# A change to a kernel

A Trainium2 kernel in raw Bass. Each change is traced through the code before it is run; then its result is given, and at the end why.

## The inputs

From the reference program:

~~~python
D_MODEL = 2048
BATCH = 1
SEQ = 1024
DEPTH = 1
CHUNK = 64
N_MEM = 256
EPS = 1e-6
ROPE_THETA = 10000.0
A_HEADS = 16
A_KV_HEADS = 2
A_GROUP = A_HEADS // A_KV_HEADS
A_HEAD_DIM = 64
A_WINDOW = 128
A_WIN_CHUNKS = A_WINDOW // CHUNK
A_WIDTH = A_HEADS * A_HEAD_DIM
B_HEADS = 4
B_NOPE = 128
B_ROPE = 64
B_V = 128
B_Q_RANK = 512
B_KV_RANK = 256
B_WIDTH = B_HEADS * B_V
Q_BLOCK = 128
M_HEADS = 4
M_HEAD_DIM = 128
M_WIDTH = M_HEADS * M_HEAD_DIM
MIX_WIDTH = A_WIDTH + B_WIDTH + M_WIDTH
IN_SPLITS = (A_WIDTH, A_KV_HEADS * A_HEAD_DIM, A_KV_HEADS * A_HEAD_DIM, A_WIDTH,
             B_Q_RANK, B_KV_RANK, B_ROPE, B_WIDTH,
             M_WIDTH, M_WIDTH)
IN_WIDTH = sum(IN_SPLITS)
kernel_name = 'hybrid_swa_mla_memxattn_gated_layer'
_drawn_inputs = setup_inputs
def setup_inputs(seed: int = 0) -> dict:
    key = jax.random.key(seed)
    ks = jax.random.split(key, 24)
    def nrm(k, shape, scale):
        return jax.random.normal(k, shape, dtype=jnp.float32) * scale
    def gain(k, shape):
        return 1.0 + 0.02 * jax.random.normal(k, shape, dtype=jnp.float32)
    x = nrm(ks[0], (BATCH, SEQ, D_MODEL), 1.0)
    mem = nrm(ks[1], (BATCH, N_MEM, D_MODEL), 1.0)
    offset = jax.random.randint(ks[2], (BATCH, 1), 0, 16, dtype=jnp.int32) * CHUNK
    positions = (offset + jnp.arange(SEQ, dtype=jnp.int32)[None, :]).astype(jnp.int32)
    return {
        'x': x,
        'mem': mem,
        'positions': positions,
        'g_in': gain(ks[3], (DEPTH, D_MODEL)),
        'w_in': nrm(ks[4], (DEPTH, D_MODEL, IN_WIDTH), D_MODEL ** -0.5),
        'a_g_q': gain(ks[5], (DEPTH, A_HEAD_DIM)),
        'a_g_k': gain(ks[6], (DEPTH, A_HEAD_DIM)),
        'a_sinks': nrm(ks[7], (DEPTH, A_HEADS), 0.5),
        'b_g_cq': gain(ks[8], (DEPTH, B_Q_RANK)),
        'b_w_q_up': nrm(ks[9], (DEPTH, B_Q_RANK, B_HEADS * (B_NOPE + B_ROPE)), B_Q_RANK ** -0.5),
        'b_g_ckv': gain(ks[10], (DEPTH, B_KV_RANK)),
        'b_w_kv_up': nrm(ks[11], (DEPTH, B_KV_RANK, B_HEADS * (B_NOPE + B_V)), B_KV_RANK ** -0.5),
        'b_g_q_nope': gain(ks[12], (DEPTH, B_NOPE)),
        'b_g_q_rope': gain(ks[13], (DEPTH, B_ROPE)),
        'b_g_k_nope': gain(ks[14], (DEPTH, B_NOPE)),
        'b_g_k_rope': gain(ks[15], (DEPTH, B_ROPE)),
        'm_g_mem': gain(ks[16], (DEPTH, D_MODEL)),
        'm_w_kv': nrm(ks[17], (DEPTH, D_MODEL, 2 * M_WIDTH), D_MODEL ** -0.5),
        'm_g_q': gain(ks[18], (DEPTH, M_HEAD_DIM)),
        'm_g_k': gain(ks[19], (DEPTH, M_HEAD_DIM)),
        'w_o': nrm(ks[20], (DEPTH, MIX_WIDTH, D_MODEL), MIX_WIDTH ** -0.5),
    }
def setup_inputs(seed=0):
    import zlib
    import numpy as np
    out = dict(_drawn_inputs(seed))
    spreads = {}
    factors = {'g_in': 8.0,
     'a_g_q': 8.0,
     'a_g_k': 8.0,
     'a_sinks': 8.0,
     'b_g_cq': 8.0,
     'b_g_ckv': 8.0,
     'b_g_q_nope': 8.0,
     'b_g_q_rope': 8.0,
     'b_g_k_nope': 8.0,
     'b_g_k_rope': 8.0,
     'm_g_mem': 8.0,
     'm_g_q': 8.0,
     'm_g_k': 8.0}
    for name, (base, spread) in spreads.items():
        noise = np.random.default_rng([zlib.crc32(name.encode()), seed]).standard_normal(out[name].shape)
        drawn = base * np.exp(spread * noise) if base else spread * noise
        out[name] = __import__('jax').numpy.asarray(drawn.astype(out[name].dtype))
    for name, factor in factors.items():
        out[name] = (out[name] * factor).astype(out[name].dtype)
    return out
~~~

## The kernel

This version passes the check below. Parts that the changes do not touch are left out, as marked.

~~~python
from contextlib import ExitStack
import concourse.bass as bass
import numpy as np
from concourse import mybir
F32 = mybir.dt.float32
F32R = mybir.dt.float32r
I32 = mybir.dt.int32
ALU = mybir.AluOpType
ACT = mybir.ActivationFunctionType
X = mybir.AxisListType.X
P = 128
D = 2048
SEQ = 1024
KT = D // P
# ... lines 15 to 21 left out
BH, BN, BR, BV = 4, 128, 64, 128
# ... lines 23 to 29 left out
TWO_PI = 2 * float(np.pi)
# ... lines 31 to 33 left out
_C2 = float(np.round((TWO_PI - _C1) * 2.0 ** 20) / 2.0 ** 20)
# ... lines 35 to 37 left out
CPG = KT // 2
CH_KR = NGROUP * CPG
CH_GATE = CH_KR + 2
NGV = 6
CH_MEM = CH_GATE + NGV * CPG
CH_OUT = CH_MEM + 2 * CPG
NCH = CH_OUT - NGV * CPG
NG = 4
GORDER = ((4, 5, 6, 0, 1, 2, 3, 7),) + (tuple(range(CPG)),) * (NGV - 1)
BUILDS = (("sums", 0), ("sums", 1), ("sums", 2), ("turn", 0), ("turn", 1), ("turn", 2), ("sums", 3), ("turn", 3))
NPAIR = KT // 2
OPV = NPAIR // 2
NCOL = D // (2 * P)
NVISIT = 2 * NCOL
NOUT = NVISIT * OPV
ZRING, HRING = 3, 2
# ... lines 54 to 59 stand in the diff
    if isinstance(value, int) and value <= 0:
        return
    e.wait_ge(sem, value)
class Steps:
    def __init__(self, engine, sem):
        self.engine, self.sem, self.n = engine, sem, 0
    def did(self, ins):
        ins.then_inc(self.sem, 1)
        self.n = self.n + 1
    def settle(self):
        self.engine.wait_ge(self.sem, self.n)
def pipelined(engine, n, body, steps=(), tail=2):
    before = [s.n for s in steps]
# ... lines 73 to 78 left out
    for last in range(n - tail, n):
        for s, b, k in zip(steps, before, per):
            s.n = b + last * k
        body(last)
def below(c, n):
    return c < n if isinstance(c, int) else True
def layer(nc, io):
    with ExitStack() as ctx:
# ... lines 87 to 100 left out
        def small(name, shape, dt=F32):
            size = int(np.prod(shape[1:])) * 4
            return at(name, shape, dt, region((size + 31) // 32 * 32))
        def inside(start, size):
            where = [start]
            def place(name, shape, dt=F32):
                t = at(name, shape, dt, where[0])
                where[0] += int(np.prod(shape[1:])) * 4
# ... lines 109 to 130 left out
        S = at("S", [P, 8, HALF], F32, RS)
# ... lines 132 to 153 left out
        ends = np.cumsum([n for _, n in row_names])
# ... lines 155 to 163 left out
        stack = small("stack", [P, BR])
# ... lines 165 to 174 left out
        nothing = small("nothing", [P, 1])
# ... lines 176 to 241 left out
        left_first = [at(f"left_first{u}", [P, 4, HALF], F32R, left_at[u][0]) for u in range(NPAIR)]
        left_second = [at(f"left_second{u}", [P, 3, HALF], F32R, left_at[u][1]) for u in range(NPAIR)]
        left_sum = [at(f"left_sum{u}", [P, 3, HALF], F32, left_at[u][2]) if u != 6 else None for u in range(NPAIR)]
        left_sumlo = [at(f"left_sumlo{u}", [P, 3, HALF], F32R, left_at[u][2]) if u != 6 else None for u in range(NPAIR)]
# ... lines 246 to 251 left out
        z = [at(f"z{i}", [P, 7, P], F32, z_at[i]) for i in range(ZRING)]
        z_lo = [at(f"z_lo{i}", [P, 7, P], F32R, z_at[i]) for i in range(ZRING)]
        zh_at = (R0 + 61440, RT + 8192)
        z_hi = [at(f"z_hi{i}", [P, 7, P], F32R, zh_at[i]) for i in range(HRING)]
        xq = at("xq", [P, 4, HALF], F32, small_at + 7680)
        part_a = at("part_a", [P, HALF], F32, small_at + 15872)
        part_b = at("part_b", [P, HALF], F32, small_at + 17920)
        assert small_at + 19968 <= nc.sbuf_usable_end
        ps = ctx.enter_context(nc.psum_tensor("ps", [P, 8, HALF], F32))
        def scratch(name, shape):
            return nc.dram_tensor(name, shape, F32, kind="Internal").ap()
# ... lines 263 to 272 left out
        w_loaded = [sem(f"w_loaded{i}") for i in range(RAW)]
        hi_ready, lo_ready, w_used = sem("hi_ready"), sem("lo_ready"), sem("w_used")
# ... lines 275 to 290 left out
        summed, p1_kept, drained = sem("summed"), sem("p1_kept"), sem("drained")
# ... lines 292 to 319 left out
        o_summed, o_drained = sem("o_summed"), sem("o_drained")
        x_added = sem("x_added")
        xq_moved = [sem(f"xq_moved{i}") for i in range(4)]
# ... lines 323 to 327 left out
        MEM_BANKS = ((P7, P6), (P3, P4))
        WARM = 19
        G_FREE = {P6: 1, P5: 2, P7: 3, P2: 4, P3: 5, P4: 6, PLAIN: 7}
# ... lines 331 to 343 left out
            return 8 + 4 * v + q
        def gate_stores(q, v):
            return 16 * (2 + v)
        def z_landed(c):
            return 16 * (len(range(c % ZRING, CH_OUT, RAW)) + c // ZRING + 1)
        def xq_in(visit):
# ... lines 350 to 359 stand in the diff
        def qr_steps(t):
            return t + min(t, SPLIT_TILES)
        @block.sync
        def _(sp):
            def load_w(n, slot, first=False, src=None):
                if not first:
                    sp.wait_ge(hi_ready, n - (RAW - 1))
                    sp.wait_ge(lo_ready, n - (RAW - 1))
                sp.dma_start(w_raw[:, slot, :], io["w"][n if src is None else src]).then_inc(w_loaded[slot], 16)
            def load_late(n):
                if n - RAW < CH_GATE:
                    sp.wait_ge(hi_ready, n - (RAW - 1))
                    sp.wait_ge(lo_ready, n - (RAW - 1))
                else:
                    sp.wait_ge(w_used, n - (RAW - 1))
                if is_gate(n):
                    v, i = gate_unit(n)
                    sp.dma_start(w_raw[:, n % RAW, 0:HALF], io["w_gate"][v * CPG + GORDER[v][i]]
                                 ).then_inc(w_loaded[n % RAW], 16)
                else:
                    sp.dma_start(w_raw[:, n % RAW, :], io["w"][n - NGV * CPG]).then_inc(w_loaded[n % RAW], 16)
            def load_x(k2):
                sp.dma_start(x_raw[:, 2 * k2:2 * k2 + 2, :],
                             io["xT"][2 * k2:2 * k2 + 2].rearrange("k p s -> p k s")).then_inc(x_loaded[k2], 16)
            sp.dma_start(w_raw[:, 0, 0:HALF], io["w"][0, :, 0:HALF]).then_inc(w0_loaded, 16)
            for half in range(2):
                tok = slice(half * HALF, (half + 1) * HALF)
                sp.dma_start(x_raw[:, 0, tok], io["xT"][0, :, tok]).then_inc(x0_loaded[half], 16)
            sp.dma_start(w_raw[:, 0, HALF:], io["w"][0, :, HALF:]).then_inc(w_loaded[0], 16)
            sp.dma_start(x_raw[:, 1, :], io["xT"][1]).then_inc(x_loaded[0], 16)
# ... lines 390 to 409 left out
            for n in range(CH_MEM + RAW, CH_OUT):
                load_w(n, n % RAW, src=n - NGV * CPG)
            sp.wait_ge(w_used, CH_MEM)
# ... lines 413 to 417 left out
            sp.wait_ge(w_used, CH_OUT)
# ... lines 419 to 445 left out
                sp.dma_start(c_q[:, par, :], mq_s[bass.ds(t * P, P), :]).then_inc(M.q_loaded[par], 16)
            sp.wait_ge(A.turned, NCHUNK)
            for t in range(6):
                load_mq(t, t % 2)
            sp.wait_ge(B.p_turned, len(BSTEPS))
            def load_z(c):
# ... lines 452 to 467 stand in the diff
            for t in range(6, TT):
                load_mq(t, t % 2)
# ... lines 470 to 482 stand in the diff
        def _(pool):
            steps = Steps(pool, pool_sem)
            g = nc.gpsimd
            steps.did(g.memset(ident[:], 0.0))
            steps.settle()
            g.affine_select(out=ident[:], in_=ident[:], compare_op=ALU.not_equal, fill=1.0, base=0,
# ... lines 489 to 491 left out
            pool.dma_start(row_gains[:], io["rows"].to_broadcast([P, row_gains.shape[-1]])).then_inc(consts_loaded, 16)
            pool.dma_start(late_gains[:], io["late"].to_broadcast([P, late_gains.shape[-1]])).then_inc(consts_loaded, 16)
            pool.dma_start(posi[:], io["positions"]).then_inc(consts_loaded, 16)
            for o in range(2):
                pool.dma_start(sinks[64 * o:64 * o + 64, :], io["sinks"][o:o + 1, :].to_broadcast([64, AJ])
# ... lines 497 to 505 left out
            for t in range(TT):
                wait(pool, nat_summed, t - 3)
                pool.dma_start(x_nat[:, t % 4, :], io["x"][t * P:(t + 1) * P, :]).then_inc(pool_loaded[t % 4], 16)
            pool.wait_ge(nat_summed, TT)
            steps.did(g.tensor_scalar(rs_col[:], rs_col[:], 1.0 / D, EPS, ALU.mult, ALU.add))
# ... lines 511 to 531 left out
            for v in range(NGV - 1):
                store_visit(v)
            last = CH_MEM - CPG
            pool.wait_ge(w_used, last + 2)
            for q in range(4):
                pool.dma_start(mem_raw[:, 4 * q:4 * q + 4, :], io["memT"][4 * q:4 * q + 4].rearrange("k p s -> p k s")
                               ).then_inc(pool_loaded[q], 16)
            pool.wait_ge(w_used, last + 4)
            pool.dma_start(m_nat[:], io["mem"].rearrange("t p n -> p t n")).then_inc(mem_nat_loaded, 16)
            pool.wait_ge(w_used, last + 5)
            pool.dma_start(uq_raw[:], io["w_q_up"].rearrange("k p n -> p k n")).then_inc(uq_loaded, 16)
            pool.wait_ge(w_used, last + 7)
            pool.dma_start(ukv_raw[:], io["w_kv_up"].rearrange("k p n -> p k n")).then_inc(ukv_loaded, 16)
            def last_times(q):
                i = gate_block(NGV - 1, q)
                pool.wait_ge(g_sig_ready, i + 1)
                g.tensor_tensor(gy[:, q, :], gy[:, q, :], g_sig[:, i % 2, :], ALU.mult).then_inc(g_done, 1)
                store_gate(i, q, 2 + 2 * NGV + q % 2, q // 2)
            root(8)
            pool.wait_ge(m_summed, 2)
            steps.did(g.tensor_scalar(ms_col[:], ms_col[:], 1.0 / D, EPS, ALU.mult, ALU.add))
# ... lines 553 to 564 left out
            for q in range(4):
                pool.wait_ge(g_stored[q], gate_stores(q, NGV))
# ... lines 567 to 577 left out
                wait(pool, M.gates_loaded, 16 * i)
                pool.wait_ge(B.gated, 3 * TT + 2 * i)
                tok = slice(2 * i * P, 2 * (i + 1) * P)
                pool.dma_start(mixed[:, AJ + BH + 2:KT, tok], gate_s[AJ + BH + 2:KT, :, tok].rearrange("j p s -> p j s")
                               ).then_inc(M.gates_loaded, 16)
            pool.wait_ge(B.p_turned, len(BSTEPS))
# ... lines 584 to 595 stand in the diff
        def _(act):
            a = nc.scalar
            act.dma_start(cols[:], io["cols"]).then_inc(g_loaded, 16)
            def high(n):
                if is_gate(n) and gate_pair(n) < NG:
                    act.wait_ge(z_made, gate_blocks_to(n))
                else:
                    act.wait_ge(w_loaded[n % RAW], 16 * (n // RAW + 1))
                if n >= CH_MEM:
                    act.wait_ge(w_used, n - 2)
                    a.activation(mw_hi[(n - CH_MEM) % 3][:], w_raw[:, n % RAW, :], ACT.Copy).then_inc(hi_ready, 1)
                    return
                wait(act, w_used, n - SPLIT + 1)
# ... lines 609 to 619 left out
            for c in range(CPG):
# ... lines 621 to 625 left out
                for k in X_TILES[c]:
                    if k == 0:
# ... lines 628 to 631 left out
                        act.wait_ge(w_loaded[0], 16)
# ... lines 633 to 639 left out
            def evacuate(group):
# ... lines 641 to 643 left out
                for t in range(TT):
                    if t < TT - 1:
                        act.wait_ge(acc_done, (TT - 1) * group + t + 1)
                    else:
                        act.wait_ge(w_used, CPG * (group + 1))
# ... lines 649 to 660 left out
            def sums_high(u):
                act.wait_ge(g_sums, BUILDS.index(("sums", u)) + 1)
# ... lines 663 to 668 left out
            def turn_high(u):
                act.wait_ge(g_sums, BUILDS.index(("turn", u)) + 1)
# ... lines 671 to 675 left out
            def keep_first(v):
                act.wait_ge(summed, 7 * v + 1)
                act.wait_ge(g_stored[0], gate_stores(0, v))
                a.activation(gy[:, 0, :], ps[:, P1, :], ACT.Copy).then_inc(p1_kept, 1)
# ... lines 680 to 698 left out
            act.wait_ge(w_used, CH_KR + 2)
            a.activation(kr_a[:], ps[:, 0:2, :].rearrange("p a n -> p (a n)"), ACT.Copy).then_inc(kr_raw, 1)
            for n in range(CH_GATE, CH_MEM):
# ... lines 702 to 713 left out
                if i == GORDER[v].index(NG - 1) + 1:
                    keep_first(v)
                if v == NGV - 1 and i >= 4:
                    memory_high(i - 4)
                if v == NGV - 1 and i == 6:
# ... lines 719 to 729 left out
            for c in range(1, CPG):
# ... lines 731 to 734 left out
                if c >= 6:
                    gate_sigmoid(gate_block(NGV - 1, c - 6))
# ... lines 737 to 749 left out
            for m in range(2):
# ... lines 751 to 754 left out
                for t in range(2):
                    act.wait_ge(mem_done, m + 1) if t == 0 else act.wait_ge(w_used, CH_MEM + CPG * (m + 1))
# ... lines 757 to 859 left out
            for step in range(TT):
                if step >= 1:
                    up_in(step)
                if step >= 2:
                    up_square(step - 2)
                if step >= 1:
                    up_out(step - 1)
                if step >= 3:
                    up_keep(step - 3)
                if step in (4, 5):
                    gate_sigmoid(gate_block(NGV - 1, step - 2))
# ... lines 871 to 884 left out
            def left_high(u, part):
                act.wait_ge(sums_made, u + 1)
                if part == 1 and u == 6:
                    for i in range(3):
                        ins = a.activation(left_second[u][:, i, :], left_s[u][i], ACT.Copy)
                    ins.then_inc(left_hi_made, 1)
                    return
                src, dst = (mixed[:, 2 * u:2 * u + 2, :], left_first[u][:]) if part == 0 else (left_sum[u][:], left_second[u][:])
                a.activation(flat(dst), flat(src), ACT.Copy).then_inc(left_hi_made, 1)
            def z_high(c):
                act.wait_ge(z_made, gate_blocks_to(CH_MEM - 1) + c + 1)
                act.wait_ge(w_used, CH_OUT + c - HRING + 1)
                a.activation(flat(z_hi[c % HRING][:]), flat(z[c % ZRING][:]), ACT.Copy).then_inc(hi_ready, 1)
# ... lines 898 to 904 left out
            for s in range(len(BSTEPS)):
# ... lines 906 to 915 left out
                if s in (14, 15):
                    left_high(0, s - 14)
                if s in (29, 30):
                    left_high(1, s - 29)
            def ahead(c):
                if c == 2:
                    act.wait_ge(B.pv, len(BSTEPS))
                if c in (2, 3):
                    left_high(2, c - 2)
                if c in (4, 5):
                    z_high(c - 4)
                if c in (6, 7):
                    left_high(3, c - 6)
# ... lines 929 to 932 left out
            for c in range(NOUT):
                visit = c // OPV
                if 2 <= c + 1 < NOUT:
                    z_high(c + 1)
                if c % OPV == OPV - 1:
                    act.wait_ge(o_summed, 6 * visit + 1)
                    wait(act, x_added, visit)
                    a.activation(part_a[:], ps[:, out_bank(visit, P1), :], ACT.Copy).then_inc(p1_kept, 1)
# ... lines 941 to 950 stand in the diff
            steps = Steps(dve, dve_sem)
            def do(ins):
                steps.did(ins)
                steps.settle()
            def low(n):
                dve.wait_ge(hi_ready, n + 1)
                if is_gate(n):
                    wide = gate_width(n)
                    v.tensor_tensor(w_rlo[:, n % RAW, 0:wide], w_raw[:, n % RAW, 0:wide],
                                    w_hi[:, n % SPLIT, 0:wide].bitcast(F32), ALU.subtract).then_inc(lo_ready, 1)
                    return
                if n >= CH_MEM:
                    v.tensor_tensor(mw_lo[(n - CH_MEM) % 3][:], w_raw[:, n % RAW, :],
                                    mw_hi[(n - CH_MEM) % 3][:].bitcast(F32), ALU.subtract).then_inc(lo_ready, 1)
                    return
                wait(dve, w_used, n - SPLIT + 1)
                v.tensor_tensor(w_lo[:, n % SPLIT, :], w_raw[:, n % RAW, :], w_hi[:, n % SPLIT, :].bitcast(F32),
                                ALU.subtract).then_inc(lo_ready, 1)
            dve.wait_ge(g_loaded, 16)
            for c in range(CPG):
# ... lines 971 to 976 left out
                for k in X_TILES[c]:
                    if k == 0:
# ... lines 979 to 985 left out
                        v.tensor_tensor(w_lo[:, 0, HALF:], w_raw[:, 0, HALF:], w_hi[:, 0, HALF:].bitcast(F32),
                                        ALU.subtract).then_inc(lo_ready, 1)
# ... lines 988 to 992 left out
            def angles():
# ... lines 994 to 1000 left out
                do(v.tensor_scalar(turns, turns, ROUND, None, ALU.add))
# ... lines 1002 to 1005 left out
                do(v.tensor_scalar(cos[:], sin[:], TWO_PI / 4, None, ALU.add))
# ... lines 1007 to 1010 left out
            def tables(gain):
                lo, hi = gain[:, 0:32], gain[:, 32:64]
                for k, (f, part) in enumerate(((cos, lo), (sin, hi), (cos, hi), (sin, lo))):
                    steps.did(v.tensor_tensor(tab[:, k], f[:], part.unsqueeze(1).to_broadcast([P, TT, 32]), ALU.mult))
                steps.settle()
            def rotary(src, dst, n, k, tmp):
# ... lines 1017 to 1029 left out
                else:
                    do(v.tensor_tensor(d2, d2, tmp, ALU.add))
            roots = [0]
            def mean_squares(pieces):
                for view, a, b, width in pieces:
                    steps.did(v.tensor_reduce(ss[:, a:b], view, X, ALU.add))
                steps.settle()
                for i, (view, a, b, width) in enumerate(pieces):
                    ins = v.tensor_scalar(ss[:, a:b], ss[:, a:b], 1.0 / width, EPS, ALU.mult, ALU.add)
                    if i + 1 < len(pieces):
                        steps.did(ins)
# ... lines 1041 to 1048 left out
            def post(group):
# ... lines 1050 to 1071 left out
                elif group in (G_AQ0, G_AQ1):
# ... lines 1073 to 1091 left out
                    def finish():
                        return (v.tensor_tensor(d2, d2, x1, ALU.add))
# ... lines 1094 to 1110 left out
            def group_gate_out(b):
# ... lines 1112 to 1117 left out
                else:
                    dve.wait_ge(w_used, CH_KR)
# ... lines 1120 to 1123 left out
            def whole_x(u, n):
                wait(dve, g_sums, built[0])
                do(v.tensor_tensor(g_x[:, 0:n, :], h_hi[:, 2 * u:2 * u + n, :].bitcast(F32),
                                   h_lo[:, 2 * u:2 * u + n, :].bitcast(F32), ALU.add))
            built = [0]
            x11, x21, x12, x22 = (g_x[:, k, half * HALF:(half + 1) * HALF] for k in range(2) for half in range(2))
            def build_sums(u):
                whole_x(u, 2)
                s1, s2, s4 = (gs[u][:, i, :] for i in range(3))
                do(v.tensor_tensor(s1, x21, x22, ALU.add))
# ... lines 1134 to 1136 left out
            def build_turn(u):
                if u < NG - 1:
                    whole_x(u, 1)
                else:
                    dve.wait_ge(g_sums, BUILDS.index(("sums", u)) + 1)
                v.tensor_tensor(g_x[:, 1, u % 2 * HALF:(u % 2 + 1) * HALF], x11, x21, ALU.subtract).then_inc(g_sums, 1)
                built[0] += 1
            def sums_low(u):
                dve.wait_ge(g_high, BUILDS.index(("sums", u)) + 1)
# ... lines 1146 to 1152 left out
            def turn_low(u):
                dve.wait_ge(g_high, BUILDS.index(("turn", u)) + 1)
                v.tensor_tensor(h_lo[:, 2 * u, HALF:], g_x[:, 1, u % 2 * HALF:(u % 2 + 1) * HALF],
                                h_hi[:, 2 * u, HALF:].bitcast(F32), ALU.subtract).then_inc(g_low, 1)
            def gate_z(n):
# ... lines 1158 to 1160 left out
                w11, w21, w22, w12, t1, t2, t4 = (w[:, i, :] for i in range(7))
                dve.wait_ge(w_loaded[n % RAW], 16 * (n // RAW + 1))
                do(v.tensor_tensor(t1, w12, w11, ALU.subtract))
                steps.did(v.tensor_tensor(t2, w22, t1, ALU.subtract))
                steps.did(v.tensor_tensor(w12, w22, w12, ALU.subtract))
                steps.settle()
                v.tensor_tensor(t4, w21, t2, ALU.subtract).then_inc(z_made, 1)
            def gate_partial(visit):
                dve.wait_ge(p1_kept, visit + 1)
                dve.wait_ge(summed, 7 * visit + 2)
                dve.wait_ge(g_stored[2], gate_stores(2, visit))
                v.tensor_tensor(gy[:, 2, :], ps[:, P6, :], gy[:, 0, :], ALU.add).then_inc(drained, 1)
# ... lines 1173 to 1175 left out
                v.tensor_tensor(gy[:, 1, :], ps[:, P5, :], gy[:, 2, :], ALU.add).then_inc(drained, 1)
# ... lines 1177 to 1179 left out
                steps.did(v.tensor_tensor(gy[:, 3, :], ps[:, P7, :], gy[:, 1, :], ALU.add))
                v.tensor_tensor(gy[:, 2, :], ps[:, P7, :], gy[:, 2, :], ALU.add).then_inc(drained, 1)
            def gate_add(visit, q):
# ... lines 1183 to 1187 left out
                else:
                    dve.wait_ge(w_used, CH_GATE + CPG * (visit + 1))
                v.tensor_tensor(gy[:, q, :], ps[:, (P2, P3, P4, PLAIN)[q], :], gy[:, q, :], ALU.add).then_inc(drained, 1)
# ... lines 1191 to 1206 left out
            def low_kr(n):
                dve.wait_ge(hi_ready, n + 1)
                second = lambda a, slot: a[:, slot, :].rearrange("p (k o d) -> p k o d", o=2, d=BR)[:, :, 1, :]
                v.tensor_tensor(second(w_hi, n % SPLIT), second(w_raw, n % RAW), second(w_hi, n % SPLIT).bitcast(F32),
                                ALU.subtract).then_inc(lo_ready, 1)
# ... lines 1212 to 1217 left out
            for group in range(1, NGROUP):
                todo = post(group - 1)
                for c in range(CPG):
                    low(group * CPG + c)
                    if c >= 1:
                        for step in todo[2 * c - 2:2 * c]:
                            step()
                    if group == G_GATE0 and c == 1:
                        v.tensor_tensor(stack[:], ident[:, 0:BR], ident[:, BR:2 * BR], ALU.add).then_inc(stacked, 1)
# ... lines 1227 to 1246 left out
            for n in range(CH_GATE, CH_MEM):
# ... lines 1248 to 1254 left out
                elif i == 0:
                    turn_low(0)
                    dve.wait_ge(g_low, BUILDS.index(("turn", 0)) + 1)
                    build_turn(2)
                    turn_low(1)
                elif i == 1:
                    turn_low(2)
                    dve.wait_ge(g_low, BUILDS.index(("turn", 2)) + 1)
# ... lines 1263 to 1269 left out
                if i == GORDER[visit].index(NG - 1) + 1:
                    gate_partial(visit)
                if visit == NGV - 1 and i >= 4:
# ... lines 1273 to 1276 left out
            for q in range(4):
                gate_add(NGV - 1, q)
# ... lines 1279 to 1285 left out
            for c in range(1, CPG):
# ... lines 1287 to 1301 left out
                if c in (3, 5):
                    gate_scale(NGV - 1, c // 2 - 1)
# ... lines 1304 to 1308 left out
            steps.did(v.memset(kr_l0[:, :, 1, :].bitcast(F32), 0.0))
            steps.did(v.tensor_copy(kr_hh[:, :, 0, :], kr_d[:, :, 0, :]))
# ... lines 1311 to 1332 left out
            gate_scale(NGV - 1, 2)
# ... lines 1334 to 1337 left out
            gate_scale(NGV - 1, 3)
# ... lines 1339 to 1343 left out
            def up_squares(t):
                square = u_fin[:, t % 2] if t < TT - 1 else u_last_sq
                rope, nope = square[:, 0:256], square[:, 256:1280]
                dve.wait_ge(u_sq, t + 1)
                wait(dve, u_rr, t)
                steps.did(v.tensor_reduce(ss[:, 0:8], nope.rearrange("p (h d) -> p h d", d=BN), X, ALU.add))
                steps.did(v.tensor_reduce(ss[:, 8:12], rope.rearrange("p (h d) -> p h d", d=BR), X, ALU.add))
                steps.settle()
                steps.did(v.tensor_scalar(ss[:, 0:8], ss[:, 0:8], 1.0 / BN, EPS, ALU.mult, ALU.add))
                steps.settle()
                v.tensor_scalar(ss[:, 8:12], ss[:, 8:12], 1.0 / BR, EPS, ALU.mult, ALU.add).then_inc(u_ms, 1)
            def up_norm(t):
# ... lines 1356 to 1358 left out
                steps.did(v.tensor_tensor(rope(u_out), rope(u_out), rr[:, 8:12].unsqueeze(2).to_broadcast([P, 4, BR]),
                                          ALU.mult))
                steps.did(v.tensor_tensor(nope(u_fin), nope(u_out), rr[:, 0:8].unsqueeze(2).to_broadcast([P, 8, BN]),
# ... lines 1362 to 1366 left out
                steps.did(v.tensor_tensor(d1, x1, table(0), ALU.mult))
                steps.did(v.tensor_tensor(u_tmp[:, 0], x2, table(1), ALU.mult))
                steps.did(v.tensor_tensor(d2, x2, table(2), ALU.mult))
                steps.did(v.tensor_tensor(u_tmp[:, 1], x1, table(3), ALU.mult))
                steps.settle()
                steps.did(v.tensor_tensor(d1, d1, u_tmp[:, 0], ALU.subtract))
                do(v.tensor_tensor(d2, d2, u_tmp[:, 1], ALU.add))
# ... lines 1374 to 1424 left out
            def a_maxima(par, first=False):
# ... lines 1426 to 1430 left out
                steps.did(v.tensor_tensor(st[:, par, 4, :], sinks[:], st[:, par, 0, :], ALU.subtract))
                return v.tensor_scalar(st[:, par, 1, :], st[:, par, 0, :], -SCALE_A, None, ALU.mult)
            def a_normal(par):
                do(v.tensor_tensor(st[:, par, 2, :], st[:, par, 2, :], st[:, par, 4, :], ALU.add))
# ... lines 1435 to 1449 left out
            def m_maxima(par):
                sc = ps[:, 2 + 2 * par:4 + 2 * par, :].rearrange("p a (g k) -> p (a g) k", k=NMEM)
                do(v.tensor_reduce(st[:, par, 0, 0:MH], sc, X, ALU.max))
                return v.tensor_scalar(st[:, par, 1, 0:MH], st[:, par, 0, 0:MH], -SCALE_M, None, ALU.mult)
            def m_normal(par):
                do(v.reciprocal(st[:, par, 3, 0:MH], st[:, par, 2, 0:MH]))
# ... lines 1456 to 1467 stand in the diff
            maximum(A, 0, 0, first=True)
            up_keep(TT - 2)
            up_norm(TT - 1)
            maximum(A, 1, 1)
            up_keep(TT - 1)
            pipelined(dve, NCHUNK // 2, tiles_of(A, NCHUNK, after=B), [steps])
            flat = lambda a: a.rearrange("p a n -> p (a n)")
            def left_sums(u, part):
# ... lines 1476 to 1478 left out
                if part == 0:
                    do(v.tensor_tensor(s1, a21, a22, ALU.add))
# ... lines 1481 to 1484 left out
            def left_low(u, part):
                dve.wait_ge(left_hi_made, 2 * u + part + 1)
                if part == 1 and u == 6:
                    for i in range(3):
                        ins = v.tensor_tensor(left_slo[u][i], left_s[u][i], left_second[u][:, i, :].bitcast(F32), ALU.subtract)
                    ins.then_inc(left_lo_made, 1)
                    return
                dst, src, hi = ((flat(mixed_lo[:, 2 * u:2 * u + 2, :]), flat(mixed[:, 2 * u:2 * u + 2, :]), left_first[u][:])
                                if part == 0 else (flat(left_sumlo[u][:]), flat(left_sum[u][:]), left_second[u][:]))
                v.tensor_tensor(dst, src, flat(hi).bitcast(F32), ALU.subtract).then_inc(left_lo_made, 1)
            def z_low(c):
                dve.wait_ge(hi_ready, CH_OUT + c + 1)
                v.tensor_tensor(flat(z_lo[c % ZRING][:]), flat(z[c % ZRING][:]), flat(z_hi[c % HRING][:]).bitcast(F32),
                                ALU.subtract).then_inc(lo_ready, 1)
# ... lines 1499 to 1502 left out
            for s in range(len(BSTEPS)):
# ... lines 1504 to 1517 left out
                if s in (22, 23):
                    left_low(0, s - 22)
                if s in (27, 28):
                    left_sums(1, s - 27)
                if s in (30, 31):
                    left_low(1, s - 30)
            def ahead(c):
# ... lines 1525 to 1532 left out
                if c in (5, 7):
                    left_low(2, c // 7)
# ... lines 1535 to 1537 left out
                m_tiles(i)
            gate(M, TT - 1, 1, TT // 2 - 1)
            def drain(visit, out, p, other):
                if p == P4:
                    dve.wait_ge(w_used, CH_OUT + OPV * (visit + 1))
                else:
                    dve.wait_ge(o_summed, 6 * visit + (P1, P6, P5, P7, P2, P3).index(p) + 1)
# ... lines 1545 to 1582 stand in the diff
                if c in (5, 13, 21):
                    for part in range(2):
                        left_sums(4 + c // 8, part)
                if c in (9, 10):
                    left_low(4, c - 9)
# ... lines 1588 to 1602 stand in the diff
        def _(pe):
            mm = nc.tensor.matmul
            def three(out, a_hi, a_lo, b_hi, b_lo, start, stop):
                mm(out, a_hi, b_hi, start=start, stop=False)
                mm(out, a_hi, b_lo, start=False, stop=False)
                return mm(out, a_lo, b_hi, start=False, stop=stop)
            def token_group(g, n0, tok_parts=None, gates=False):
                for c in range(CPG):
                    slot, n = c % SPLIT, n0 + c
                    if tok_parts != 0 or c > 0:
                        pe.wait_ge(lo_ready, n + 1)
                    for kk in range(2):
                        k = 2 * c + kk
                        if tok_parts == 0 and c == 0:
                            pe.wait_ge(w0_ready, 2) if kk == 0 else pe.wait_ge(lo_ready, 1)
# ... lines 1618 to 1637 left out
                    ins.then_inc(w_used, 1)
# ... lines 1639 to 1646 left out
            for k in range(KT):
                n, w = CH_KR + k // CPG, slice(k % CPG * P, (k % CPG + 1) * P)
                if k % CPG == 0:
                    pe.wait_ge(lo_ready, n + 1)
# ... lines 1651 to 1656 left out
                if k % CPG == CPG - 1:
                    ins.then_inc(w_used, 1)
            def gate_product(n, p, start, stop):
                u, r, i = gate_pair(n), RIGHT[p], LEFT[p]
# ... lines 1661 to 1670 left out
            for n in range(CH_GATE, CH_MEM):
                visit, i = gate_unit(n)
                order, u = GORDER[visit], gate_pair(n)
                plain_first, last = order[0] >= NG, i == CPG - 1
                pe.wait_ge(lo_ready, n + 1)
                if u < NG:
                    if visit == 0:
                        pe.wait_ge(g_low, BUILDS.index(("turn", u)) + 1)
                    for p in (P1, P6, P5, P7, P2, P3, P4):
                        own = p in (P1, P6, P5, P7)
# ... lines 1681 to 1683 left out
                        elif start and p == P1:
                            pe.wait_ge(p1_kept, visit)
# ... lines 1686 to 1688 left out
                else:
# ... lines 1690 to 1693 left out
                    for bank, half, right in ((P2, 0, (0, 1)), (P3, 0, (3, 2)), (P4, 1, (0, 1)), (PLAIN, 1, (3, 2))):
                        tok = slice(half * HALF, (half + 1) * HALF)
                        for k in range(2):
                            col = slice(right[k] * P, (right[k] + 1) * P)
                            ins = three(ps[:, bank, :], w_hi[:, n % SPLIT, col], w_rlo[:, n % RAW, col],
                                        h_hi[:, 2 * u + k, tok], h_lo[:, 2 * u + k, tok],
                                        u == NG and k == 0 and (bank == PLAIN or plain_first), last and k == 1)
                        if last and bank != PLAIN:
                            ins.then_inc(summed, 1)
                ins.then_inc(w_used, 1)
# ... lines 1704 to 1714 left out
            for m in range(2):
                for c in range(CPG):
                    n = CH_MEM + CPG * m + c
                    pe.wait_ge(lo_ready, n + 1)
                    for kk in range(2):
# ... lines 1720 to 1722 left out
                        for t in range(2):
                            if k == 0:
                                pe.wait_ge(drained, 7 * (NGV - 1) + G_FREE[P7] if m == 0 else 7 * NGV)
# ... lines 1726 to 1730 left out
                    ins.then_inc(w_used, 1)
                    if (m, c) == (0, 1):
# ... lines 1733 to 1735 left out
                        for t in range(TT):
                            ins = mm(ps[:, 2, t * BR:(t + 1) * BR], kr_again[:, t * P:(t + 1) * P], stack[:], start=True,
# ... lines 1738 to 1878 left out
            def begin(at_, last, n_last, k):
                if k >= 1:
                    pe.wait_ge(last.exp, n_last - 2 + k)
# ... lines 1882 to 1927 left out
            for step in range(TT):
                if step >= 1:
                    up_in(step)
                    up(step - 1)
                if step >= 3:
                    up_back(step - 3)
# ... lines 1934 to 1973 left out
                        pe.wait_ge(A.gated, NCHUNK)
                    value(B, s - 1, (s - 1) % 2, None)
                turn_p(B, s, s % 2)
            def left_low(u, p):
                i = LEFT[p]
                if i < 4:
# ... lines 1980 to 1986 stand in the diff
                ins = three(ps[:, out_bank(visit, p), :], hi[:, r, :], lo[:, r, :], left, left_low(u, p), c % OPV == 0, last)
                if last and p != P4:
                    ins.then_inc(o_summed, 1)
                return ins
            def out_begun(part):
                if part == 0:
                    pe.wait_ge(lo_ready, CH_OUT + 1)
                    pe.wait_ge(left_lo_made, 2)
                    pe.wait_ge(M.qT, TT)
                    product(0, P1)
                elif part == 1:
                    pe.wait_ge(M.exp, TT)
                    product(0, P5)
                    product(0, P7)
                else:
                    product(0, P2)
                    product(0, P3)
            last_b = (B, len(BSTEPS) - 1, 1, None)
# ... lines 2005 to 2011 stand in the diff
                    product(0, P4)
                    pe.wait_ge(M.gated, TT)
                    ins = product(0, P6)
# ... lines 2015 to 2027 stand in the diff
    from concourse.bass_utils import run_bass_kernel_spmd
    f = lambda a: np.ascontiguousarray(np.asarray(a))
    tiles = lambda a: a.reshape(-1, P, a.shape[-1])
    x0, mem0 = f(x)[0], f(mem)[0]
    w = f(w_in)[0]
    cuts = np.cumsum([AH * AD, AKV * AD, AKV * AD, AH * AD, BQR, BKVR, BR, BH * BV, MH * MD, MH * MD])
    aq, ak, av, ag, cq, ckv, kr, bg, mq, mg = np.split(w, cuts[:-1], axis=1)
    paired = lambda a: a.reshape(a.shape[0], AKV, AJ, AD).transpose(0, 2, 1, 3).reshape(a.shape[0], -1)
    wo = f(w_o)[0]
    wo = np.concatenate([paired(wo[:AH * AD].T).T, wo[AH * AD:]], 0)
# ... lines 2038 to 2040 left out
    front = np.concatenate([ak, av, ckv, cq, paired(aq), mq, paired(ag), bg, mg], 1)
    split = NGROUP * HALF
    gate_blocks = front[:, split:].reshape(CPG, 2, P, NGV, 2, P).transpose(3, 0, 2, 1, 4, 5)
    w_gate = np.stack([gate_blocks[:, :, :, 0, 0], gate_blocks[:, :, :, 1, 0], gate_blocks[:, :, :, 1, 1],
                       gate_blocks[:, :, :, 0, 1]], 3).reshape(NGV * CPG, P, HALF)
    stream = np.concatenate([
        chunks(front[:, :split]),
        np.concatenate([kr, kr], 1).reshape(2, CPG, P, P).transpose(0, 2, 1, 3).reshape(2, P, CPG * P),
        chunks(f(m_w_kv)[0]),
    ], 0)
    assert stream.shape[0] == NCH
    q_up = f(b_w_q_up)[0].reshape(BQR, BH, BN + BR)
    q_up = np.concatenate([q_up[:, :, :BN].reshape(BQR, -1), q_up[:, :, BN:].reshape(BQR, -1)], 1)
# ... lines 2054 to 2060 stand in the diff
        "positions": f(positions)[0].reshape(TT, P).T.astype(np.int32),
        "sinks": f(a_sinks)[0].reshape(AKV, AJ // 2, 2).transpose(2, 0, 1).reshape(2, AJ),
        "cols": np.concatenate([f(g_in)[0].reshape(KT, P).T, f(m_g_mem)[0].reshape(KT, P).T, f(b_g_q_nope).T,
                                f(b_g_k_nope).T], 1),
        "late": np.concatenate([f(b_g_q_rope), f(b_g_k_rope), f(m_g_k)], 1),
        "rows": np.concatenate([f(a_g_q), f(a_g_k), f(b_g_cq), f(b_g_ckv), f(m_g_q), (10000.0 ** (-np.arange(0, AD, 2, dtype=np.float64) / AD)
                                           ).astype(np.float32)[None]], 1),
    }
    nc = bacc.Bacc("TRN2", target_bir_lowering=False, num_devices=1, dynamic_dma_scratch_size=2048)
    sent, io = {}, {}
    for name, a in arrays.items():
        a = np.ascontiguousarray(a)
        sent[f"in_{name}"] = a
        io[name] = nc.dram_tensor(f"in_{name}", a.shape, mybir.dt.from_np(a.dtype), kind="ExternalInput").ap()
    io["yT"] = nc.dram_tensor("out_y", (KT, P, SEQ), F32, kind="ExternalOutput").ap()
    layer(nc, io)
    r = run_bass_kernel_spmd(nc, [sent], core_ids=[0])
    return np.ascontiguousarray(r.results[0]["out_y"].reshape(D, SEQ).T).reshape(1, SEQ, D)
~~~

## The check

Each version is built for the chip and then run in the instruction-level simulator with its race detector on. The run must end, and the outputs must be finite and agree with the reference within bounds. A version can fail by a data race, a semaphore race, a deadlock, NaN or inf, wrong values, a read of memory that it has not written, or a refusal by the build. The simulator fills memory that was never written with NaN and refuses most reads of bytes that still belong to an earlier tile.

## Change 1, to the kernel above

~~~diff
--- before.py
+++ after.py
@@ -54,6 +54,7 @@
 P1, P6, P5, P7, P2, P3, P4, PLAIN = range(8)
 LEFT = {P1: 0, P7: 1, P2: 2, P4: 3, P5: 4, P6: 5, P3: 6}
 RIGHT = {P1: 0, P2: 1, P3: 2, P7: 3, P5: 4, P6: 5, P4: 6}
+ZPART = {P5: 0, P1: 1, P7: 2, P3: 3, P2: 4, P6: 5, P4: 6}
 RAW = 3
 SPLIT = 2
 def wait(e, sem, value):
@@ -350,10 +351,12 @@
             return 32 * visit + 16
         def unit(c):
             return c // OPV // NCOL * OPV + c % OPV
-        DRAINS = (P6, P5, P7, P1, P7, P2, P3, P4)
-        NDRAIN = len(DRAINS) + 1
+        D_P1, D_P6, D_P5, D_P7, D_P7_AGAIN, D_P2, D_P3, D_XQ3, D_P4 = range(1, 10)
+        NDRAIN = D_P4
+        FREED = {P1: D_P6, P6: D_P6, P5: D_P5, P7: D_P7_AGAIN, P2: D_P2, P3: D_P3, P4: D_P4}
+        STORED = (D_P2, D_P3, D_P4, D_XQ3)
         def drained_to(visit, p):
-            return NDRAIN * visit + len(DRAINS) - DRAINS[::-1].index(p)
+            return NDRAIN * visit + FREED[p]
         def out_bank(visit, p):
             return (7 * visit + p) % 8
         SPLIT_TILES = TT - 3
@@ -452,16 +455,16 @@
                 sp.wait_ge(w_used, CH_OUT + c - ZRING + 1)
                 if c == 2:
                     sp.wait_ge(B.pv, len(BSTEPS))
-                sp.dma_start(z[c % ZRING][:, 0:4, :], io["w_out"][c // OPV % NCOL * NPAIR + unit(c)]).then_inc(w_loaded[c % ZRING], 16)
+                sp.dma_start(z[c % ZRING][:, 1:5, :], io["w_out"][c // OPV % NCOL * NPAIR + unit(c)]).then_inc(w_loaded[c % ZRING], 16)
             def quad(a, visit, q):
                 return a[2 * (visit % NCOL) + q % 2, :, q // 2 * HALF:(q // 2 + 1) * HALF]
             def load_xq(visit, quads):
                 for q in quads:
                     wait(sp, xq_moved[q], 32 * visit)
                     sp.dma_start(xq[:, q, :], quad(io["xT"] if visit < NCOL else y_s, visit, q)).then_inc(xq_moved[q], 16)
-            def store_y(visit):
-                for q in range(4):
-                    sp.wait_ge(o_drained, NDRAIN * visit + 6 + q)
+            def store_y(visit, quads):
+                for q in quads:
+                    sp.wait_ge(o_drained, NDRAIN * visit + STORED[q])
                     sp.dma_start(quad(y_s if visit < NCOL else io["yT"], visit, q), xq[:, q, :]).then_inc(xq_moved[q], 16)
             for c in range(2):
                 load_z(c)
@@ -470,13 +473,15 @@
             for c in range(2, NOUT):
                 load_z(c)
                 if c >= OPV and c % OPV == 2:
-                    store_y(c // OPV - 1)
+                    store_y(c // OPV - 1, (0, 1))
                 if c % OPV == 3:
+                    if c >= OPV:
+                        store_y(c // OPV - 1, (3, 2))
                     load_xq(c // OPV, (0, 1))
                 if c >= OPV and c % OPV == 0:
                     load_xq(c // OPV - 1, (2, 3))
             load_xq(NVISIT - 1, (2, 3))
-            store_y(NVISIT - 1)
+            store_y(NVISIT - 1, (0, 1, 3, 2))
             for q in range(4):
                 sp.wait_ge(xq_moved[q], 32 * NVISIT)
         @block.gpsimd
@@ -584,12 +589,12 @@
             pool.dma_start(mixed[:, AJ + BH:AJ + BH + 2, :], gate_s[AJ + BH:AJ + BH + 2].rearrange("j p s -> p j s")
                            ).then_inc(late_gates, 16)
             for c in range(NOUT):
-                w11, w21, w22, w12, t1, t2, t4 = (z[c % ZRING][:, i, :] for i in range(7))
+                parts = z[c % ZRING]
+                t1, w22, w21, t2, t4 = (parts[:, i, :] for i in (0, 3, 4, 5, 6))
                 pool.wait_ge(w_loaded[c % ZRING], z_landed(c))
-                steps.did(g.tensor_tensor(t1, w12, w11, ALU.subtract))
+                steps.did(g.tensor_tensor(parts[:, 0:3:2, :], parts[:, 2:4, :], parts[:, 1:3, :], ALU.subtract))
                 steps.settle()
                 steps.did(g.tensor_tensor(t2, w22, t1, ALU.subtract))
-                steps.did(g.tensor_tensor(w12, w22, w12, ALU.subtract))
                 steps.settle()
                 g.tensor_tensor(t4, w21, t2, ALU.subtract).then_inc(z_made, 1)
         @block.scalar
@@ -941,10 +946,15 @@
                 if c in (6, 14):
                     for part in range(2):
                         left_high(4 + c // 8, part)
-                if c in (29, 30):
-                    act.wait_ge(w_used, CH_OUT + c)
-                    for part in range(2):
-                        left_high(c - 23, part)
+                if c == 29:
+                    act.wait_ge(w_used, CH_OUT + 29)
+                    left_high(6, 0)
+                    left_high(6, 1)
+                if c == 30:
+                    act.wait_ge(w_used, CH_OUT + 30)
+                    left_high(7, 0)
+                if c == 32:
+                    left_high(7, 1)
         @block.vector
         def _(dve):
             v = nc.vector
@@ -1456,12 +1466,13 @@
                 return v.tensor_tensor(c_p[:, par], c_p[:, par], st[:, par, 3, 0:MH].unsqueeze(2)
                                        .to_broadcast([P, MH, NMEM]), ALU.mult)
             for step in range(TT):
+                if step >= 1:
+                    up_squares(step - 1)
                 if step >= 3:
                     up_keep(step - 3)
                 if step + 1 < TT:
                     up_in(step + 1)
                 if step >= 1:
-                    up_squares(step - 1)
                     up_norm(step - 1)
             up_squares(TT - 1)
             up_keep(TT - 3)
@@ -1545,38 +1556,41 @@
                 v.tensor_tensor(out, ps[:, out_bank(visit, p), :], other, ALU.add).then_inc(o_drained, 1)
             def first_sums(visit):
                 at_ = NDRAIN * visit
+                dve.wait_ge(xq_moved[0], xq_in(visit))
+                drain(visit, xq[:, 0, :], P1, xq[:, 0, :])
                 dve.wait_ge(p1_kept, NGV + visit + 1)
                 drain(visit, part_a[:], P6, part_a[:])
-                dve.wait_ge(o_drained, at_ + 1)
+            def second_sums(visit):
+                at_ = NDRAIN * visit
+                dve.wait_ge(o_drained, at_ + D_P6)
                 drain(visit, part_b[:], P5, part_a[:])
                 drain(visit, part_a[:], P7, part_a[:])
-                dve.wait_ge(xq_moved[0], xq_in(visit))
-                drain(visit, xq[:, 0, :], P1, xq[:, 0, :])
-                dve.wait_ge(o_drained, at_ + 2)
+                dve.wait_ge(o_drained, at_ + D_P5)
                 dve.wait_ge(xq_moved[1], xq_in(visit))
                 steps.did(v.tensor_tensor(xq[:, 1, :], part_b[:], xq[:, 1, :], ALU.add))
                 drain(visit, part_b[:], P7, part_b[:])
-                dve.wait_ge(o_drained, at_ + 4)
                 drain(visit, xq[:, 0, :], P2, xq[:, 0, :])
                 steps.settle()
                 drain(visit, xq[:, 1, :], P3, xq[:, 1, :])
             def last_sums(visit):
                 at_ = NDRAIN * visit
-                dve.wait_ge(o_drained, at_ + 5)
+                dve.wait_ge(o_drained, at_ + D_P7_AGAIN)
                 dve.wait_ge(xq_moved[2], xq_in(visit))
                 v.tensor_tensor(xq[:, 2, :], part_a[:], xq[:, 2, :], ALU.add).then_inc(x_added, 1)
+                dve.wait_ge(xq_moved[3], xq_in(visit))
+                v.tensor_tensor(xq[:, 3, :], part_b[:], xq[:, 3, :], ALU.add).then_inc(o_drained, 1)
                 dve.wait_ge(x_added, visit + 1)
                 drain(visit, xq[:, 2, :], P4, xq[:, 2, :])
-                dve.wait_ge(xq_moved[3], xq_in(visit))
-                v.tensor_tensor(xq[:, 3, :], part_b[:], xq[:, 3, :], ALU.add).then_inc(o_drained, 1)
             for c in range(NOUT):
                 visit, i = divmod(c, OPV)
+                if i == OPV - 1:
+                    first_sums(visit)
                 if 2 <= c + 1 < NOUT:
                     z_low(c + 1)
+                if i == OPV - 1:
+                    second_sums(visit)
                 if i == 0 and visit >= 1:
                     last_sums(visit - 1)
-                if i == OPV - 1:
-                    first_sums(visit)
                 if c == 0:
                     left_low(3, 0)
                     left_low(3, 1)
@@ -1588,15 +1602,15 @@
                 if c in (17, 18):
                     left_low(5, c - 17)
                 if c == 29:
+                    left_low(6, 0)
+                if c == 30:
                     dve.wait_ge(w_used, CH_OUT + 29)
                     left_sums(7, 0)
                     left_sums(7, 1)
-                if c == 30:
-                    left_low(6, 0)
                 if c == 32:
                     left_low(6, 1)
+                if c == 33:
                     left_low(7, 0)
-                if c == 33:
                     left_low(7, 1)
             last_sums(NVISIT - 1)
         @block.tensor
@@ -1980,7 +1994,7 @@
                     return mixed_lo[:, 2 * u + i // 2, i % 2 * HALF:(i % 2 + 1) * HALF]
                 return left_slo[u][i - 4]
             def product(c, p):
-                visit, u, r, last = c // OPV, unit(c), RIGHT[p], c % OPV == OPV - 1
+                visit, u, r, last = c // OPV, unit(c), ZPART[p], c % OPV == OPV - 1
                 hi, lo = z_hi[c % HRING], z_lo[c % ZRING]
                 i = LEFT[p]
                 left = left_first[u][:, i, :] if i < 4 else left_second[u][:, i - 4, :]
@@ -2005,7 +2019,8 @@
             pipelined(pe, TT // 2, tiles_of(M, TT, before=last_b, beside=out_begun))
             out_begun(2)
             value(M, TT - 1, 1, TT // 2 - 1)
-            for c in range(NOUT):
+            order = (P1, P6, P5, P7, P2, P3, P4)
+            for c in range(NOUT - 2):
                 visit, u = c // OPV, unit(c)
                 pe.wait_ge(lo_ready, CH_OUT + c + 1)
                 if c == 0:
@@ -2015,13 +2030,26 @@
                 else:
                     if visit % NCOL == 0:
                         pe.wait_ge(left_lo_made, 2 * u + 2)
-                    for p in (P1, P6, P5, P7, P2, P3, P4):
+                    for p in order:
                         if c % OPV == 0 and p != P1:
                             pe.wait_ge(o_drained, drained_to(visit - 1, p - 1))
                         elif c % OPV == 0 and visit >= 2:
                             pe.wait_ge(o_drained, drained_to(visit - 2, P4))
                         ins = product(c, p)
                 ins.then_inc(w_used, 1)
+            c = NOUT - 2
+            pe.wait_ge(lo_ready, CH_OUT + c + 1)
+            for p in order[:4]:
+                product(c, p)
+            pe.wait_ge(lo_ready, CH_OUT + c + 2)
+            for p in order[:4]:
+                product(c + 1, p)
+            for p in order[4:]:
+                ins = product(c, p)
+                if p == P4:
+                    ins.then_inc(w_used, 1)
+                ins = product(c + 1, p)
+            ins.then_inc(w_used, 1)
 def kernel(x, mem, positions, g_in, w_in, a_g_q, a_g_k, a_sinks, b_g_cq, b_w_q_up, b_g_ckv, b_w_kv_up, b_g_q_nope,
            b_g_q_rope, b_g_k_nope, b_g_k_rope, m_g_mem, m_w_kv, m_g_q, m_g_k, w_o):
     import concourse.bacc as bacc
@@ -2054,7 +2082,7 @@
     kv_up = f(b_w_kv_up)[0].reshape(BKVR, BH, BN + BV)
     kv_up = np.concatenate([kv_up[:, :, :BN].reshape(BKVR, -1), kv_up[:, :, BN:].reshape(BKVR, -1)], 1)
     w_out = wo.reshape(NPAIR, 2, P, NCOL, 2, P).transpose(3, 0, 2, 1, 4, 5)
-    w_out = np.stack([w_out[:, :, :, 0, 0], w_out[:, :, :, 1, 0], w_out[:, :, :, 1, 1], w_out[:, :, :, 0, 1]], 3)
+    w_out = np.stack([w_out[:, :, :, 0, 0], w_out[:, :, :, 0, 1], w_out[:, :, :, 1, 1], w_out[:, :, :, 1, 0]], 3)
     arrays = {
         "w": stream, "w_gate": w_gate, "w_out": w_out.reshape(NOUT, P, 4, P), "xT": tiles(x0.T), "memT": tiles(mem0.T), "mem": tiles(mem0), "x": x0,
         "w_q_up": tiles(q_up), "w_kv_up": tiles(kv_up),
~~~

### Trace

1. The hunks in order.
 - Constants: `ZPART` is new.
 - Drain table: `D_*`, `NDRAIN`, `FREED` and `STORED` replace `DRAINS` on semaphore `o_drained`.
 - Sync: the z load goes to slots 1:5, and `store_y` is split by quads (3,2).
 - Pool: one strided subtract makes two z parts.
 - Scalar: `left_high` for u 7 is rescheduled.
 - Vector: `up_squares` moves up in its step. `first_sums` is split, P1 drains first, and xq3 comes before P4. `left_low` and `left_sums` move.
 - Tensor: `product` uses `ZPART`, and the last two chunks interleave.
 - Host: the `w_out` stack order changes.

2. z parts. The host now stacks w11, w12, w22, w21, and the DMA puts them in slots 1, 2, 3, 4. The Pool writes `parts[:, 0:3:2, :]` from `parts[:, 2:4, :]` minus `parts[:, 1:3, :]`. Slot 0 = w12-w11 (t1) and slot 2 = w22-w12. Does the in-place slot 2 spoil an input? Output block 0 reads slots 2 and 1 and writes slot 0. Block 1 reads slots 3 and 2 and writes slot 2, so every read of slot 2 precedes or coincides with its own write. After `steps.settle()`, t2 = w22-t1 goes to slot 5. After another settle, t4 = w21-t2 goes to slot 6. `ZPART` gives P5:0, P1:1, P7:2, P3:3, P2:4, P6:5, P4:6, the same matrices that `RIGHT` selected before. All seven slots are written before `z_high`. This closes in values.

3. Reuse of z bytes. The DMA for c waits `w_used` at CH_OUT+c-2, and the Pool waits on that DMA. Slot 4 is now written by the DMA, where the Pool wrote it before. For c = 0 to 2 its former tenant depends on `z_at`, which is left out. The printed waits are `B.p_turned` and, for c = 2, `B.pv`. No fault can be shown there.

4. Drain counts per visit. The increments in program order are P1=1, P6=2, P5=3, P7=4, P7 again=5, P2=6, P3=7, xq3=8, P4=9. `FREED` takes the last reader for P7 (5) and D_P6 for P1. The latter is needed because the Scalar copy of P1 is known finished only after the Vector has waited on `p1_kept`. The PE waits `drained_to(visit - 1, p - 1)`. With `(7 * visit + p) % 8`, bank p of visit v is bank p-1 of visit v-1, and P1 takes index 6 of visit v-2. The counts agree.

5. Data within the sums. `part_a` is written by the P6 drain and read after `at_ + D_P6`. `part_b` is read after `at_ + D_P5`. The removed wait `at_ + 4` protected xq0's P1 drain, which is now number 1 and covered by the wait for 2. xq1 is covered by `steps.settle()`. `last_sums` waits for 5, which covers both parts. Quad 3 is stored at 8 and quad 2 at 9, matching their final writes.

6. Stores and loads at v = 1. At c=6 the queue stores quads 0 and 1 of visit 0 (counts 6, 7). At c=7 it stores 3 and 2 (counts 8, 9), then loads quads 0 and 1 of visit 1 after `xq_moved` reaches 32. At c=8 it loads quads 2 and 3. `last_sums(0)` runs in Vector iteration 4 and needs the loads issued at sync c=4. `first_sums(1)` in iteration 7 needs the load from sync c=7, which needs only work of iteration 4. No cycle. For v=15, the load at c=63 and the final load and store close likewise. From visit 8 on, `y_s` reads follow landed stores of the same q.

7. `first_sums` before `z_low(c+1)`. At c=7 the Vector waits for P1 and P6 of chunk 7, whose `lo_ready` came in iteration 6. It also waits `p1_kept`, which the Scalar gives after `z_high(8)`. That needs load 8, the Pool and `w_used` CH_OUT+7, none of which needs `z_low(8)`. Closed.

8. Left operands. Vector c=29: `left_low(6,0)` needs `left_hi_made` 13, and the Scalar's 13th follows `w_used` CH_OUT+29. Vector c=30: `z_low(31)` then `left_sums(7)`, which the Scalar's `left_high(7,0)` at c=30 awaits after its own `z_high(31)`. Scalar c=32 makes number 16, and Vector c=33 consumes 15 and 16. The PE needs 14 at chunk 34 and 16 at chunk 35. Order and counts hold, with no cycle.

9. PE tail. NOUT=64, so c=62 and 63 use z_hi slots 0 and 1 and z_lo slots 2 and 0. `z_high(63)` waits for `w_used` CH_OUT+62, already given by chunk 61. So waiting `lo_ready` CH_OUT+64 midway through chunk 62 does not block. The `o_summed` order stays P1, P6, P5, P7, P2, P3. `w_used` rises once on chunk 62's P4 and once on chunk 63's. Each p keeps its own bank, so accumulation is undisturbed.

10. `up_squares(step - 1)` now precedes `up_in(step + 1)` on the Vector engine. It waits `u_sq` = step, and the Scalar runs `up_square(step-1)` in its step+1 after its own `up_in(step+1)`. Could the Scalar's `up_in` need the Vector's? The bodies of `up_in` on all three engines are left out, so this stays open without a finding.

11. P1 is read by two engines. Scalar: `act.wait_ge(o_summed, 6 * visit + 1)`, `wait(act, x_added, visit)`, then it copies `ps[:, out_bank(visit, P1), :]` to `part_a` with an increment of `p1_kept`. Vector: `dve.wait_ge(xq_moved[0], xq_in(visit))`, then `drain(visit, xq[:, 0, :], P1, xq[:, 0, :])`, which itself waits only `o_summed` 6*visit+1. `p1_kept` is waited one line later. Before the change the P1 drain stood behind `p1_kept` and two further drains, so the Scalar read was finished. At visit 0 both wait `o_summed` 1 and then read bank 0 on all 128 partitions, 512 columns each. `x_added` at visit 0 imposes nothing, and for later visits it was reached at the previous `last_sums`. Does `z_high(c+1)` on the Scalar order them? It may delay the Scalar, but nothing orders the Vector against it.

12. Does a pair of reads matter? Bytes cannot change, so in the plain sense of a data race the pair is harmless. The Trainium skill's PSUM page, however, says that any two of the three engines on one bank and quadrant at once raise a collision, a ScalarE read against a VectorE read included, and that colliding reads return mostly wrong data. Step 11 is exactly that pattern in all 16 visits.

13. Weighing. Layout, counts, stores, the tail and the left schedule close. Open from left-out lines are slot 4's former tenant and the `up_in` dependency. The one concrete fault is the unordered Scalar and Vector access to the P1 bank, a PSUM bank conflict. The doubt is whether the detector counts read against read. The forecast is a bank conflict reported as a race; if reads are exempt, the version most likely passes.

Verdict before the run: it fails with a data race (chance of passing: 46 in 100).

### Result

The version failed with a data race.

~~~text
PsumBankConflict: PSUM bank conflict (core 0): Activation READ(ps) and the earlier DVE READ(ps) both use PSUM bank 0, partitions 0-31, and nothing orders them: the earlier instruction is DVE instruction #1010 and engine Activation is only synchronized with DVE instructions through #1009.
Prior Instruction I-5080 : DVE TensorTensor wait:S[o_summed]>=1 out=[dt.float32@xq_203_set:[[2048, 128], [1, 512]]] in=[dt.float32@ps_set:[[4096, 128], [1, 512]], dt.float32@xq_203_set:[[2048, 128], [1, 512]]] op=AluOpType.add  update:S[o_drained]++1
Current Instruction I-2821 : ACT Activation wait:S[o_summed]>=1 out=[dt.float32@part_a_204_set:[[512, 128], [1, 512]]] in=[dt.float32@ps_set:[[4096, 128], [1, 512]], 0, 1, 0] func=ActivationFunctionType.Copy  update:S[p1_kept]++1
~~~

## Trying a fix

Steps 11 and 12 found this: DVE I-5080 (#1010) is the P1 drain, and Activation I-2821 is the copy raising `p1_kept`. Activation is synchronized only through #1009. Moving the existing `p1_kept` wait before that drain supplies the order for every visit.

~~~diff
--- before.py
+++ after.py
@@ -1557,7 +1557,7 @@
             def first_sums(visit):
                 at_ = NDRAIN * visit
+                dve.wait_ge(p1_kept, NGV + visit + 1)
                 dve.wait_ge(xq_moved[0], xq_in(visit))
                 drain(visit, xq[:, 0, :], P1, xq[:, 0, :])
-                dve.wait_ge(p1_kept, NGV + visit + 1)
                 drain(visit, part_a[:], P6, part_a[:])
             def second_sums(visit):
~~~

The Activation copy now completes before the Vector P1 drain reads the bank. P1 still drains first, so `FREED` and `STORED` keep their counts. The copy needs no result of that drain, and the wait already stood one line later, so no cycle is added. The remaining risk is a fault hidden behind visit 0, in the left-operand schedule, the later stores or the interleaved tail; their printed counts agree. Chance of passing: 89 in 100.

The patched version passed the check.

The pass confirms that a `p1_kept` wait before the P1 drain is enough; the patched version was not run on a chip. The patch cures the fault with one moved line. It gives up the overlap of the two P1 reads, while P1 stays first and the rest of the change stands. The check reported no other fault in the patched version. No run tested the tail or the left schedule alone.

## Why change 1 failed

The rule that decides is in the Trainium skill's PSUM page: two engines may not use one bank and quadrant at once, and a ScalarE read against a VectorE read counts. The page reports the error and wrong data on trn2, so an overlap would harm a chip (not run). Before the change, `dve.wait_ge(p1_kept, NGV + visit + 1)` headed `first_sums` and protected the P1 drain.

The trace in hindsight. The forecast was right, by the right cause; steps 11 and 12 decided it. One detail is false. Step 11 says that the old drain stood behind "`p1_kept` and two further drains"; the old `first_sums` issued three first, P6, P5 and P7. The conclusion is unaffected.

The failing run settles the doubt in steps 12 and 13: the detector counts read against read. The patched version keeps the z layout and the `up_squares` move, so its pass settles for the simulator the open points of step 3 (slot 4's former tenant) and step 10 (`up_in`). Both rested on left-out lines.

To carry over. When a PSUM drain is moved earlier, check that every other engine's access to the same bank and quadrant, reads included, is still ordered with it: either the drain waits for that access, by a wait standing before the drain, or that access waits for the drain to complete. Here the drain's own wait stood one line too late, and the Scalar copy did not wait for the drain.
